# Depthwise-convolution taps for every fourth feature tile moved from the Pool engine to the Vector engine, with the semaphores and Pool set-up around them

A Trainium2 kernel in raw Bass, reviewed for correctness before it was run.

## The reference

~~~python
import math
import jax, jax.numpy as jnp
from jax import lax
import numpy as np
D_MODEL = 1024
BATCH = 1
SEQ = 256
DEPTH = 1
SSD_EXPAND = 2
D_INNER = SSD_EXPAND * D_MODEL
SSD_HEAD_DIM = 64
SSD_HEADS = D_INNER // SSD_HEAD_DIM
SSD_GROUPS = 8
SSD_STATE = 128
SSD_CONV = 5
SSD_CHUNK = 128
CONV_DIM = D_INNER + 2 * SSD_GROUPS * SSD_STATE
ATTN_HEAD_DIM = 64
ATTN_Q_HEADS = D_MODEL // ATTN_HEAD_DIM
ATTN_KV_HEADS = 4
ATTN_WIDTH = ATTN_Q_HEADS * ATTN_HEAD_DIM
KV_WIDTH = ATTN_KV_HEADS * ATTN_HEAD_DIM
WINDOW = 128
BLOCK = 128
N_BUCKETS = 32
MAX_DISTANCE = 128
D_FF = 4 * D_MODEL
EPS = 1e-6
IN_SPLITS = (D_INNER, CONV_DIM, 2 * SSD_HEADS, ATTN_WIDTH, KV_WIDTH, KV_WIDTH, 2 * D_MODEL)
N_IN = sum(IN_SPLITS)
def rmsnorm(x, g):
    xf = x.astype(jnp.float32)
    y = xf * lax.rsqrt(jnp.mean(xf * xf, axis=-1, keepdims=True) + EPS)
    return (y * g.astype(jnp.float32)).astype(x.dtype)
def split_cols(t, sizes):
    idx, acc = [], 0
    for s in sizes[:-1]:
        acc += s
        idx.append(acc)
    return jnp.split(t, idx, axis=-1)
def depthwise_conv(u, w, b):
    pad = (SSD_CONV - 1) // 2
    y = lax.conv_general_dilated(u, w.astype(u.dtype), window_strides=(1,), padding=[(pad, pad)],
                                 dimension_numbers=('NWC', 'WIO', 'NWC'),
                                 feature_group_count=u.shape[-1])
    return y + b.astype(u.dtype)
def segsum_exp(a):
    cs = jnp.cumsum(a, axis=-1)
    diff = cs[..., :, None] - cs[..., None, :]
    L = a.shape[-1]
    mask = jnp.tril(jnp.ones((L, L), dtype=bool))
    return jnp.exp(jnp.where(mask, diff, -jnp.inf))
def ssd_scan(x, dt, a, b, c):
    Bsz, S, G, R, P = x.shape
    N = b.shape[-1]
    nc, L = S // SSD_CHUNK, SSD_CHUNK
    x = x.reshape(Bsz, nc, L, G, R, P)
    dt = dt.reshape(Bsz, nc, L, G, R)
    b = b.reshape(Bsz, nc, L, G, N)
    c = c.reshape(Bsz, nc, L, G, N)
    a_dt = jnp.moveaxis(dt * a, 2, -1)
    a_cs = jnp.cumsum(a_dt, axis=-1)
    xdt = x * dt[..., None]
    decay = segsum_exp(a_dt)
    cb = jnp.einsum('bclgn,bcsgn->bcgls', c, b)
    y_diag = jnp.einsum('bcgls,bcgrls,bcsgrp->bclgrp', cb, decay, xdt)
    decay_states = jnp.exp(a_cs[..., -1:] - a_cs)
    states = jnp.einsum('bclgn,bcgrl,bclgrp->bcgrpn', b, decay_states, xdt)
    chunk_decay = jnp.exp(a_cs[..., -1])
    def step(h, inp):
        st, dec = inp
        return h * dec[..., None, None] + st, h
    h0 = jnp.zeros((Bsz, G, R, P, N), x.dtype)
    _, prev = lax.scan(step, h0, (jnp.moveaxis(states, 1, 0), jnp.moveaxis(chunk_decay, 1, 0)))
    prev = jnp.moveaxis(prev, 0, 1)
    y_off = jnp.einsum('bclgn,bcgrpn,bcgrl->bclgrp', c, prev, jnp.exp(a_cs))
    return (y_diag + y_off).reshape(Bsz, S, G, R, P)
def gated_rmsnorm(y, z, w):
    u = y * jax.nn.silu(z.astype(jnp.float32))
    ug = u.reshape(u.shape[:-1] + (SSD_GROUPS, D_INNER // SSD_GROUPS))
    ug = ug * lax.rsqrt(jnp.mean(ug * ug, axis=-1, keepdims=True) + EPS)
    return ug.reshape(u.shape) * w.astype(jnp.float32)
def ssd_branch(z, xbc, dt_raw, conv_w, conv_b, dt_bias, a_log, d_skip, norm_w, w_out):
    Bsz, S = z.shape[:2]
    G, R, P, N = SSD_GROUPS, SSD_HEADS // SSD_GROUPS, SSD_HEAD_DIM, SSD_STATE
    xbc = jax.nn.silu(depthwise_conv(xbc, conv_w, conv_b))
    xs, bs, cs = split_cols(xbc, (D_INNER, G * N, G * N))
    xs = xs.astype(jnp.float32).reshape(Bsz, S, G, R, P)
    bs = bs.astype(jnp.float32).reshape(Bsz, S, G, N)
    cs = cs.astype(jnp.float32).reshape(Bsz, S, G, N)
    dt = jax.nn.softplus(dt_raw.astype(jnp.float32).reshape(Bsz, S, 2, G, R)
                         + dt_bias.astype(jnp.float32).reshape(2, G, R))
    a = -jnp.exp(a_log.astype(jnp.float32)).reshape(2, G, R)
    y_fwd = ssd_scan(xs, dt[:, :, 0], a[0], bs, cs)
    fl = lambda t: jnp.flip(t, axis=1)
    y_bwd = fl(ssd_scan(fl(xs), fl(dt[:, :, 1]), a[1], fl(bs), fl(cs)))
    y = y_fwd + y_bwd + xs * d_skip.astype(jnp.float32).reshape(G, R, 1)
    y = gated_rmsnorm(y.reshape(Bsz, S, D_INNER), z, norm_w)
    return y.astype(z.dtype) @ w_out
def t5_bucket(rel):
    nb = N_BUCKETS // 2
    max_exact = nb // 2
    ret = jnp.where(rel > 0, nb, 0)
    n = jnp.abs(rel)
    nf = jnp.maximum(n, 1).astype(jnp.float32)
    large = max_exact + (jnp.log(nf / max_exact) / math.log(MAX_DISTANCE / max_exact)
                         * (nb - max_exact)).astype(jnp.int32)
    large = jnp.minimum(large, nb - 1)
    return ret + jnp.where(n < max_exact, n, large)
def window_attention(q, k, v, sink, rel_table):
    Bsz, S = q.shape[:2]
    nb = S // BLOCK
    rep = ATTN_Q_HEADS // ATTN_KV_HEADS
    qb = q.reshape(Bsz, nb, BLOCK, ATTN_KV_HEADS, rep, ATTN_HEAD_DIM)
    def band(t):
        t = t.reshape(Bsz, S, ATTN_KV_HEADS, ATTN_HEAD_DIM)
        t = jnp.pad(t, ((0, 0), (BLOCK, BLOCK), (0, 0), (0, 0)))
        t = t.reshape(Bsz, nb + 2, BLOCK, ATTN_KV_HEADS, ATTN_HEAD_DIM)
        return jnp.concatenate([t[:, :-2], t[:, 1:-1], t[:, 2:]], axis=2)
    kb, vb = band(k), band(v)
    logits = jnp.einsum('bnqgrd,bnkgd->bngrqk', qb, kb).astype(jnp.float32) * (ATTN_HEAD_DIM ** -0.5)
    i = jnp.arange(BLOCK)[:, None]
    j = jnp.arange(3 * BLOCK)[None, :]
    rel = j - BLOCK - i
    bias = rel_table[t5_bucket(rel)].astype(jnp.float32)
    bias = jnp.transpose(bias, (2, 0, 1)).reshape(ATTN_KV_HEADS, rep, BLOCK, 3 * BLOCK)
    kpos = jnp.arange(nb)[:, None] * BLOCK + j - BLOCK
    valid = (jnp.abs(rel) <= WINDOW)[None] & ((kpos >= 0) & (kpos < S))[:, None, :]
    logits = jnp.where(valid[None, :, None, None], logits + bias, -jnp.inf)
    sink_l = sink.astype(jnp.float32).reshape(1, 1, ATTN_KV_HEADS, rep, 1, 1)
    m = jnp.maximum(jnp.max(logits, axis=-1, keepdims=True), sink_l)
    p = jnp.exp(logits - m)
    p = p / (jnp.sum(p, axis=-1, keepdims=True) + jnp.exp(sink_l - m))
    out = jnp.einsum('bngrqk,bnkgd->bnqgrd', p.astype(v.dtype), vb)
    return out.reshape(Bsz, S, ATTN_WIDTH)
def first_inputs(seed: int = 0) -> dict:
    key = jax.random.key(seed)
    ks = jax.random.split(key, 24)
    f32 = jnp.float32
    nrm = lambda k, shape, s: jax.random.normal(k, shape, f32) * s
    gain = lambda k, shape: 1.0 + 0.05 * jax.random.normal(k, shape, f32)
    dt0 = jnp.exp(jax.random.uniform(ks[10], (DEPTH, 2, SSD_HEADS), f32, math.log(1e-3), math.log(1e-1)))
    return {
        'x': jax.random.normal(ks[0], (BATCH, SEQ, D_MODEL), f32),
        'pre_mix_norm': gain(ks[1], (DEPTH, D_MODEL)),
        'w_in': nrm(ks[2], (DEPTH, D_MODEL, N_IN), D_MODEL ** -0.5),
        'b_gate': nrm(ks[3], (DEPTH, 2 * D_MODEL), 0.1),
        'conv_w': nrm(ks[4], (DEPTH, SSD_CONV, 1, CONV_DIM), SSD_CONV ** -0.5),
        'conv_b': nrm(ks[5], (DEPTH, CONV_DIM), 0.02),
        'dt_bias': dt0 + jnp.log(-jnp.expm1(-dt0)),
        'a_log': jnp.log(jax.random.uniform(ks[6], (DEPTH, 2, SSD_HEADS), f32, 1.0, 16.0)),
        'd_skip': gain(ks[7], (DEPTH, SSD_HEADS)),
        'ssd_norm': gain(ks[8], (DEPTH, D_INNER)),
        'w_ssd_out': nrm(ks[9], (DEPTH, D_INNER, D_MODEL), D_INNER ** -0.5),
        'attn_sink': nrm(ks[11], (DEPTH, ATTN_Q_HEADS), 0.5),
        'rel_bias_table': nrm(ks[12], (N_BUCKETS, ATTN_Q_HEADS), 0.5),
        'w_attn_out': nrm(ks[13], (DEPTH, ATTN_WIDTH, D_MODEL), ATTN_WIDTH ** -0.5),
        'w_o': nrm(ks[14], (DEPTH, D_MODEL, D_MODEL), D_MODEL ** -0.5),
        'post_mix_norm': gain(ks[15], (DEPTH, D_MODEL)),
        'pre_mlp_norm': gain(ks[16], (DEPTH, D_MODEL)),
        'w_mlp_in': nrm(ks[17], (DEPTH, D_MODEL, D_FF), D_MODEL ** -0.5),
        'w_mlp_out': nrm(ks[18], (DEPTH, D_FF, D_MODEL), D_FF ** -0.5),
        'post_mlp_norm': gain(ks[19], (DEPTH, D_MODEL)),
    }
def first_block(x, pre_mix_norm, w_in, b_gate, conv_w, conv_b, dt_bias, a_log, d_skip, ssd_norm,
              w_ssd_out, attn_sink, rel_bias_table, w_attn_out, w_o, post_mix_norm,
              pre_mlp_norm, w_mlp_in, w_mlp_out, post_mlp_norm):
    for l in range(DEPTH):
        h = rmsnorm(x, pre_mix_norm[l])
        proj = h @ w_in[l]
        z, xbc, dt_raw, q, k, v, gates = split_cols(proj, IN_SPLITS)
        y_ssd = ssd_branch(z, xbc, dt_raw, conv_w[l], conv_b[l], dt_bias[l], a_log[l],
                           d_skip[l], ssd_norm[l], w_ssd_out[l])
        y_attn = window_attention(q, k, v, attn_sink[l], rel_bias_table) @ w_attn_out[l]
        g = jax.nn.sigmoid((gates + b_gate[l]).astype(jnp.float32)).astype(x.dtype)
        g_ssd, g_attn = g[..., :D_MODEL], g[..., D_MODEL:]
        mixed = (g_ssd * y_ssd + g_attn * y_attn) @ w_o[l]
        x = x + rmsnorm(mixed, post_mix_norm[l])
        h = rmsnorm(x, pre_mlp_norm[l])
        f = jnp.square(jax.nn.relu(h @ w_mlp_in[l])) @ w_mlp_out[l]
        x = x + rmsnorm(f, post_mlp_norm[l])
    return x
GRID_W = 64
N_HEADS = 8
HEAD_DIM = 64
ATTN_WIDTH_2 = N_HEADS * HEAD_DIM
CONV_WIDTH = D_MODEL // 2
CONV_K = 3
WIN_ROWS_MAX = 8
WIN_COLS = 16
Q_COL_BLOCK = 16
KEY_COL_SPAN = 32
D_FF_2 = 4 * D_MODEL
NEG_INF = -1e30
PROJ_SPLITS = [ATTN_WIDTH_2, ATTN_WIDTH_2, ATTN_WIDTH_2, CONV_WIDTH, CONV_WIDTH, CONV_WIDTH, D_MODEL]
PROJ_WIDTH = 3 * ATTN_WIDTH_2 + 3 * CONV_WIDTH + 2 * D_MODEL
def rms_norm(x, g):
    xf = x.astype(jnp.float32)
    xf = xf * lax.rsqrt(jnp.mean(xf * xf, axis=-1, keepdims=True) + EPS)
    return xf.astype(x.dtype) * g
def _na_indices(rows):
    kr = min(WIN_ROWS_MAX, rows)
    r = np.arange(rows)
    row_start = np.clip(r - kr // 2, 0, rows - kr)
    key_rows = row_start[:, None] + np.arange(kr)[None, :]
    rel_r = key_rows - r[:, None] + WIN_ROWS_MAX - 1
    ncb = GRID_W // Q_COL_BLOCK
    j = np.arange(ncb)
    cb_start = np.clip(j * Q_COL_BLOCK - WIN_COLS // 2, 0, GRID_W - KEY_COL_SPAN)
    key_cols = cb_start[:, None] + np.arange(KEY_COL_SPAN)[None, :]
    q_cols = j[:, None] * Q_COL_BLOCK + np.arange(Q_COL_BLOCK)[None, :]
    win_start = np.clip(q_cols - WIN_COLS // 2, 0, GRID_W - WIN_COLS)
    kc = key_cols[:, None, :]
    col_mask = (kc >= win_start[..., None]) & (kc < win_start[..., None] + WIN_COLS)
    rel_c = np.clip(kc - q_cols[..., None] + WIN_COLS - 1, 0, 2 * WIN_COLS - 2)
    key_tok = key_rows[:, None, :, None] * GRID_W + key_cols[None, :, None, :]
    key_tok = key_tok.reshape(rows, ncb, kr * KEY_COL_SPAN).astype(np.int32)
    mask = np.broadcast_to(col_mask[:, :, None, :], (ncb, Q_COL_BLOCK, kr, KEY_COL_SPAN))
    mask = mask.reshape(ncb, Q_COL_BLOCK, kr * KEY_COL_SPAN)
    return kr, key_tok, rel_r.astype(np.int32), rel_c.astype(np.int32), mask
def neighbourhood_attention(q, k, v, rpb):
    B, S, H, dh = q.shape
    rows = S // GRID_W
    kr, key_tok, rel_r, rel_c, mask = _na_indices(rows)
    ncb = GRID_W // Q_COL_BLOCK
    qb = q.reshape(B, rows, ncb, Q_COL_BLOCK, H, dh)
    kb = k[:, key_tok]
    vb = v[:, key_tok]
    s = jnp.einsum('brjqhd,brjkhd->bhrjqk', qb, kb).astype(jnp.float32) * (dh ** -0.5)
    bias = rpb[:, rel_r[:, None, None, :, None], rel_c[None, :, :, None, :]]
    bias = bias.reshape(H, rows, ncb, Q_COL_BLOCK, kr * KEY_COL_SPAN).astype(jnp.float32)
    s = jnp.where(jnp.asarray(mask), s + bias[None], NEG_INF)
    p = jax.nn.softmax(s, axis=-1).astype(v.dtype)
    o = jnp.einsum('bhrjqk,brjkhd->brjqhd', p, vb)
    return o.reshape(B, S, H * dh)
def short_gated_conv(cb, cc, ch, w):
    z = cc * ch
    zp = jnp.pad(z, ((0, 0), (1, 1), (0, 0)))
    conv = zp[:, :-2] * w[0] + zp[:, 1:-1] * w[1] + zp[:, 2:] * w[2]
    return cb * conv
def second_inputs(seed: int = 0) -> dict:
    key = jax.random.key(seed)
    ks = jax.random.split(key, 16)
    f32 = jnp.float32
    def nrm(k, shape, scale):
        return jax.random.normal(k, shape, f32) * scale
    return {
        "x": nrm(ks[0], (BATCH, SEQ, D_MODEL), 1.0),
        "norm1_g": 1.0 + nrm(ks[1], (DEPTH, D_MODEL), 0.02),
        "w_in": nrm(ks[2], (DEPTH, D_MODEL, PROJ_WIDTH), D_MODEL ** -0.5),
        "q_norm_g": 1.0 + nrm(ks[3], (DEPTH, HEAD_DIM), 0.02),
        "k_norm_g": 1.0 + nrm(ks[4], (DEPTH, HEAD_DIM), 0.02),
        "rpb": nrm(ks[5], (DEPTH, N_HEADS, 2 * WIN_ROWS_MAX - 1, 2 * WIN_COLS - 1), 0.5),
        "conv_w": nrm(ks[6], (DEPTH, CONV_K, CONV_WIDTH), CONV_K ** -0.5),
        "w_attn_branch": nrm(ks[7], (DEPTH, ATTN_WIDTH_2, D_MODEL), ATTN_WIDTH_2 ** -0.5),
        "w_conv_branch": nrm(ks[8], (DEPTH, CONV_WIDTH, D_MODEL), CONV_WIDTH ** -0.5),
        "w_o": nrm(ks[9], (DEPTH, D_MODEL, D_MODEL), D_MODEL ** -0.5),
        "norm2_g": 1.0 + nrm(ks[10], (DEPTH, D_MODEL), 0.02),
        "w_mlp_in": nrm(ks[11], (DEPTH, D_MODEL, D_FF_2), D_MODEL ** -0.5),
        "w_mlp_out": nrm(ks[12], (DEPTH, D_FF_2, D_MODEL), D_FF_2 ** -0.5),
    }
def second_block(x, norm1_g, w_in, q_norm_g, k_norm_g, rpb, conv_w, w_attn_branch,
              w_conv_branch, w_o, norm2_g, w_mlp_in, w_mlp_out):
    B, S, _ = x.shape
    split_pts = [int(p) for p in np.cumsum(PROJ_SPLITS)]
    for l in range(DEPTH):
        u = rms_norm(x, norm1_g[l])
        proj = u @ w_in[l]
        q, k, v, cb, cc, ch, ga, gb = jnp.split(proj, split_pts, axis=-1)
        q = rms_norm(q.reshape(B, S, N_HEADS, HEAD_DIM), q_norm_g[l])
        k = rms_norm(k.reshape(B, S, N_HEADS, HEAD_DIM), k_norm_g[l])
        v = v.reshape(B, S, N_HEADS, HEAD_DIM)
        y_a = neighbourhood_attention(q, k, v, rpb[l]) @ w_attn_branch[l]
        y_b = short_gated_conv(cb, cc, ch, conv_w[l]) @ w_conv_branch[l]
        merged = jax.nn.sigmoid(ga) * y_a + jax.nn.sigmoid(gb) * y_b
        x = x + merged @ w_o[l]
        h = rms_norm(x, norm2_g[l]) @ w_mlp_in[l]
        x = x + jnp.square(jax.nn.relu(h)) @ w_mlp_out[l]
    return x
def setup_inputs(seed=0):
    out = dict(first_inputs(seed))
    for name, value in second_inputs(seed + 1).items():
        if name != "x":
            out[name + "_2"] = value
    return out
def reference(
    x, pre_mix_norm, w_in, b_gate, conv_w, conv_b, dt_bias, a_log, d_skip, ssd_norm, w_ssd_out,
    attn_sink, rel_bias_table, w_attn_out, w_o, post_mix_norm, pre_mlp_norm, w_mlp_in,
    w_mlp_out, post_mlp_norm, norm1_g_2, w_in_2, q_norm_g_2, k_norm_g_2, rpb_2, conv_w_2,
    w_attn_branch_2, w_conv_branch_2, w_o_2, norm2_g_2, w_mlp_in_2, w_mlp_out_2,
):
    x = first_block(
        x, pre_mix_norm, w_in, b_gate, conv_w, conv_b, dt_bias, a_log, d_skip, ssd_norm,
        w_ssd_out, attn_sink, rel_bias_table, w_attn_out, w_o, post_mix_norm, pre_mlp_norm,
        w_mlp_in, w_mlp_out, post_mlp_norm,
    )
    return second_block(
        x, norm1_g_2, w_in_2, q_norm_g_2, k_norm_g_2, rpb_2, conv_w_2, w_attn_branch_2,
        w_conv_branch_2, w_o_2, norm2_g_2, w_mlp_in_2, w_mlp_out_2,
    )
_drawn_inputs = setup_inputs
def setup_inputs(seed=0):
    import zlib
    import numpy as np
    out = dict(_drawn_inputs(seed))
    spreads = {}
    factors = {'attn_sink': 8.0,
     'norm1_g_2': 4.884,
     'q_norm_g_2': 64.0,
     'k_norm_g_2': 64.0,
     'norm2_g_2': 35.408,
     'rpb_2': 8.0}
    for name, (base, spread) in spreads.items():
        noise = np.random.default_rng([zlib.crc32(name.encode()), seed]).standard_normal(out[name].shape)
        drawn = base * np.exp(spread * noise) if base else spread * noise
        out[name] = __import__('jax').numpy.asarray(drawn.astype(out[name].dtype))
    for name, factor in factors.items():
        out[name] = (out[name] * factor).astype(out[name].dtype)
    return out
~~~

## The kernel before

This version passed the check below.

Parts that the change does not touch are left out, as marked.

~~~python
import math
from contextlib import ExitStack
import concourse.bass as bass
from concourse import mybir
F32 = mybir.dt.float32
F32R = mybir.dt.float32r
I32 = mybir.dt.int32
ALU = mybir.AluOpType
ACT = mybir.ActivationFunctionType
AX_X = mybir.AxisListType.X
P = 128
TOK = 256
RT = TOK // P
D = 1024
EPS = 1e-6
NEG = -1e30
D_INNER = 2048
HEADS = 32
GROUPS = 8
PER_GROUP = HEADS // GROUPS
GW = D_INNER // GROUPS
CONV_TAPS = 5
XBC = 4096
XBC_CHUNKS = XBC // 512
PAD = 2
XROW = TOK + 2 * PAD
Q_HEADS = 16
HD = 64
COL_Z, COL_XBC, COL_DT, COL_Q, COL_KV, COL_GATE = 0, 2048, 6144, 6208, 7232, 7744
BIAS_W = 3 * P
REL_W = 512
LOG1P_TERMS = 8
HEADS2 = 8
RPB_ROWS, RPB_COLS = 15, 31
GRID_W = 64
XROW2 = TOK + 2
RAW_RING = 3
SPLIT_RING = 3
AHEAD = 2
PIECE = 2048
S_Q = 0
S_DT = 4
S_KV = 5
S_XBC = 7
S_Z = 23
S_GATE = 31
S_AO = 39
S_SO = 43
S_WO = 51
S_MI = 55
S_MO = 71
# ... lines 52 to 63 left out
SLOTS = 147
PARAMS = [
# ... lines 66 to 69 left out
PARAM_AT = {}
for _name, _width in PARAMS:
    PARAM_AT[_name] = (sum(w for n, w in PARAMS[:len(PARAM_AT)]), _width)
PARAM_COLS = sum(w for _, w in PARAMS)
FIRST_PARAMS = P + 32
STRETCHES = [
# ... lines 76 to 96 left out
def build(nc, w_stream, w_dt, x_in, params_in, table_in, onehot_in, gate_bias_in, post_in, rpb_in,
# ... lines 98 to 100 left out
    with ctx:
# ... lines 102 to 108 left out
        def param(name):
            first, width = PARAM_AT[name]
            return params[:, first:first + width]
        ident = param("ident")
        flip = param("flip")
        tri = param("tri").rearrange("p (m k) -> p m k", m=4)
        gain = param("gain").rearrange("p (n k) -> p n k", n=4)
        ssd_gain = param("ssd_gain")
        conv_w = param("conv_w").rearrange("p (t k) -> p t k", t=CONV_TAPS)
        conv_b = param("conv_b")
        conv_w2 = param("conv_w2").rearrange("p (t k) -> p t k", t=3)
# ... lines 120 to 141 left out
        hstat = scratch("hstat", [P, 3, 2 * RT * HEADS2])
        y_off = scratch("y_off", [P, RT, GW])
        junk = at("junk", [P, GW], 157760)
        assert top[0] <= 83968, top[0]
# ... lines 146 to 152 left out
        btok = at("btok", [P, RT, 1024], 133120)
        conv_in = [at(f"conv_in{i}", [P, 4, XROW], 141376 + 8256 * i) for i in range(2)]
        conv_acc = [at(f"conv_acc{i}", [P, 4, TOK], 141376 + 8256 * i + 4160) for i in range(2)]
        xtok = at("xtok", [P, RT, D_INNER], 159584)
        dtw = at("dtw", [P, 6, RT, 2 * HEADS], 159584)
# ... lines 158 to 175 left out
        ndt = at("ndt", [P, RT, 2 * HEADS], 158272)
        unit = at("unit", [P, P], 158784, F32R)
        adt_wide = at("adt_wide", [P, 4, 4, HEADS], 175968)
        ndt_wide = at("ndt_wide", [P, 4, 4, HEADS], 184160)
# ... lines 180 to 202 left out
        logit2 = [at(f"logit2_{i}", [P, 4, TOK], 161856 + 4096 * i) for i in range(2)]
        prob_t2 = [at(f"prob_t2_{i}", [P, RT, 4, P], 170048 + 4096 * i) for i in range(2)]
        bias2 = at("bias2", [P, RT, HEADS2, TOK], 178240)
        gates2 = at("gates2", [P, RT, 2 * D], 194624)
        o2_hi = at("o2_hi", [P, 4, TOK], 108544, F32R)
        o2_lo = at("o2_lo", [P, 4, TOK], 112640, F32R)
        scale_wide = at("scale_wide", [P, RT, P], 198656)
        scale_row = at("scale_row", [P, 2, TOK], 199680)
        ps = ctx.enter_context(nc.psum_tensor("ps", [P, 8, 512], F32))
        def sem(name):
            return ctx.enter_context(nc.semaphore(name))
        landed = [sem(f"piece_landed{i}") for i in range(RAW_RING)]
        hi_ready, lo_ready, piece_done = sem("hi_ready"), sem("lo_ready"), sem("piece_done")
        filled = [sem(f"bank_filled{b}") for b in range(8)]
        drained = [sem(f"bank_drained{b}") for b in range(8)]
        act_chain, dve_chain = sem("act_chain"), sem("dve_chain")
        x_landed = [sem(f"x_landed{r}") for r in range(RT)]
        first_params_landed, params_landed, rel_landed = (
            sem("first_params_landed"), sem("params_landed"), sem("rel_landed"))
        row_one, rel_saved, bias1_landed = sem("row_one"), sem("rel_saved"), sem("bias1_landed")
        pads_zero, a_ready = sem("pads_zero"), sem("a_ready")
        ssq_ready, meansq_ready, root_ready = sem("ssq_ready"), sem("meansq_ready"), sem("root_ready")
        hn_ready, turned_hi, x_ready = sem("hn_ready"), sem("turned_hi"), sem("x_ready")
        dt_neg, dt_exp, adt_ready, state_scaled = sem("dt_neg"), sem("dt_exp"), sem("adt_ready"), sem("state_scaled")
        negmax_ready, exp_ready, prob_ready, ot_hi_ready = (
            sem("negmax_ready"), sem("exp_ready"), sem("prob_ready"), sem("ot_hi_ready"))
        conv_tap0, conv_tapped, conv_silu = sem("conv_tap0"), sem("conv_tapped"), sem("conv_silu")
        conv_tapped_too, inverse_ready, ndt_ready = sem("conv_tapped_too"), sem("inverse_ready"), sem("ndt_ready")
        decay_scaled, far_ready, x_state_ready = sem("decay_scaled"), sem("far_ready"), sem("x_state_ready")
        pool_chain = sem("pool_chain")
        adt_wide_ready, cum_hi_ready, tables_ready, cum_s_ready = (
            sem("adt_wide_ready"), sem("cum_hi_ready"), sem("tables_ready"), sem("cum_s_ready"))
        gated, gsq_ready, gmean_ready, groot_ready, y_normed = (
            sem("gated"), sem("gsq_ready"), sem("gmean_ready"), sem("groot_ready"), sem("y_normed"))
        gate_bias_landed, gate_bias_rest, gate_ready = (
            sem("gate_bias_landed"), sem("gate_bias_rest"), sem("gate_ready"))
        mixed_ready, post_landed = sem("mixed_ready"), sem("post_landed")
        square_ready, ff_hi_ready, ff_ready = (
            sem("square_ready"), sem("ff_hi_ready"), sem("ff_ready"))
        bias2_landed, bias2_masked = sem("bias2_landed"), sem("bias2_masked")
        hsum_ready, hmean_ready, hroot_ready, qk_normed = (
            sem("hsum_ready"), sem("hmean_ready"), sem("hroot_ready"), sem("qk_normed"))
        tap2_ready, conv2_ready, co_hi_ready, co_ready = (
            sem("tap2_ready"), sem("conv2_ready"), sem("co_hi_ready"), sem("co_ready"))
        scale_ready, wide_ready = sem("scale_ready"), sem("wide_ready")
        out_saved = sem("out_saved")
        uses, fills, where = [0] * 8, [0] * 8, {}
        def ready(eng, key):
            eng.wait_ge(*where[key][2])
        def emptied(eng, key):
            eng.wait_ge(drained[where[key][0]], where[key][1] + 1)
        def drain_of(key):
            return drained[where[key][0]], 1
        def bank(key):
            return where[key][0]
        block = ctx.enter_context(nc.Block())
        @block.tensor
        def _(pe):
            def claim(key, b):
                if uses[b]:
                    pe.wait_ge(drained[b], uses[b])
                where[key] = [b, uses[b], None]
                uses[b] += 1
            def fill_of(key):
# ... lines 267 to 283 left out
            def stream_hi_first(s):
                name, form, chunk, part, opens, closes = slots[s]
                hi, lo = w_hi[s % SPLIT_RING], w_lo[s % SPLIT_RING]
                turned_first, key = hi_first[name]
# ... lines 288 to 296 left out
                def product(o, act, w, kt, tokens, cols, first, last):
                    k, c = 4 * part + kt, slice(kt * 512 + cols.start, kt * 512 + cols.stop)
                    a, b = act[:, k, tokens], w[:, c]
                    return pe.matmul(o, a if form == "tok" else b, b if form == "tok" else a, start=first, stop=last,
                                     skip_group_check=True)
                for kt in range(4):
                    if kt % 2 == 0:
                        pe.wait_ge(turned_hi, turned_first + 2 * part + kt // 2 + 1)
                    for h, lead, o, tokens, cols in regions:
                        product(o, ht_hi, hi, kt, tokens, cols, opens and lead and kt == 0, False)
                        product(o, ht_hi, lo, kt, tokens, cols, False, False)
                emptied(pe, (key, 2 * part)), emptied(pe, (key, 2 * part + 1))
                for h, lead, o, tokens, cols in regions:
                    for kt in range(4):
# ... lines 311 to 314 left out
                if closes:
                    where[(name, chunk, 1)][2] = (piece_done, s + 1)
                    pair[0] ^= 1
            def stream(s, between=None):
                name, form, chunk, part, opens, closes = slots[s]
                hi, lo = w_hi[s % SPLIT_RING], w_lo[s % SPLIT_RING]
                pe.wait_ge(lo_ready, s + 1)
# ... lines 322 to 324 left out
                if form == "acc":
                    a_hi, a_lo = gathered[name]
                    tiles = [(n, r) for r in range(RT) for n in range(2)] if closes else \
                        [(n, r) for n in range(2) for r in range(RT)]
                    if name in hi_first and part == 0:
                        turned_first, key = hi_first[name]
                        for n, r in tiles:
# ... lines 332 to 347 left out
                    for n, r in tiles:
# ... lines 349 to 351 left out
                        for kt in range(2):
                            k = 2 * part + kt
                            cols = slice(kt * 1024 + n * 512, kt * 1024 + n * 512 + 512)
                            ins = three(ps[:, b, :], a_hi[:, k, r * P:r * P + P],
# ... lines 356 to 563 left out
            for s in range(SLOTS):
# ... lines 565 to 573 left out
                if name in ("mo", "mo2"):
                    pe.wait_ge(ff_ready, part + 1 + (16 if name == "mo2" else 0))
                if name == "ab2" and opens:
                    emptied(pe, ("a2o", 3))
# ... lines 578 to 580 left out
                if s == 0:
                    pe.wait_ge(params_landed, 16)
                    pe.wait_ge(rel_landed, 32)
                    pe.wait_ge(row_one, 1)
# ... lines 585 to 662 left out
        def _(sp):
# ... lines 664 to 666 left out
            for s in range(SLOTS):
# ... lines 668 to 674 left out
                if s == 1:
                    sp.dma_start(params[:, FIRST_PARAMS:], params_in[:, FIRST_PARAMS:]).then_inc(params_landed, 16)
            for r in range(RT):
                for n in range(2):
# ... lines 679 to 685 left out
        def _(act):
# ... lines 687 to 782 left out
            for s in range(SLOTS):
                if s + AHEAD < SLOTS:
                    split_hi(s + AHEAD)
                name, form, chunk, part, opens, closes = slots[s]
                if s == 0:
                    ready(act, "rel")
                    act.activation(rel_row[:, :], ps[0:Q_HEADS, 4, :], ACT.Copy).then_inc(*drain_of("rel"))
                if s == 1:
                    act.wait_ge(params_landed, 16)
                    act.activation(a_pos[:, :], param("a_log"), ACT.Exp).then_inc(a_ready, 1)
                if name == "q" and closes:
                    for half in range(2):
                        ready(act, ("q", chunk, half))
                        f = 4 * chunk + 2 * half
                        act.activation(q_t[:, f:f + 2, ::-1],
                                       ps[:, bank(("q", chunk, half)), :].rearrange("p (a b) -> p a b", a=2),
                                       ACT.Copy).then_inc(*drain_of(("q", chunk, half)))
                if name == "kv" and closes:
                    for half, dest in enumerate((k_t, v_tok)):
                        ready(act, ("kv", 0, half))
                        act.activation(dest[:, :, :],
                                       ps[:, bank(("kv", 0, half)), :].rearrange("p (a b) -> p a b", a=2),
                                       ACT.Copy).then_inc(*drain_of(("kv", 0, half)))
                if s == S_DT + 1:
                    act.wait_ge(dt_neg, 1)
                    act.activation(dtw[:, 2], dtw[:, 1], ACT.Exp).then_inc(dt_exp, 1)
                if s >= 11 and (s - 11) % 2 == 0 and (s - 11) // 2 < 8:
                    c = (s - 11) // 2
                    act.wait_ge(conv_tapped, 3 * (c + 1))
                    act.wait_ge(conv_tapped_too, c + 1)
                    if c == 4:
                        ready(act, ("a1o", 7))
                    dest = conv_acc[c % 2][:, :, :] if c < 4 else bc[:, 4 * (c - 4):4 * (c - 4) + 4, :]
                    act.activation(dest, conv_acc[c % 2][:, :, :], ACT.Silu).then_inc(conv_silu, 1)
                if 0 <= s - 10 < 8 and s % 2:
                    values_hi(s - 10)
                if s >= 11 and (s - 11) % 2 == 0 and (s - 11) // 2 < 6:
                    c = (s - 11) // 2
                    ready(act, ("turn", c, 0))
                    if c == 0:
                        act.wait_ge(ndt_ready, 1)
                    dest = xtok[:, 0, c * 512:c * 512 + 512] if c < 4 else \
                        btok[:, 0, (c - 4) * 512:(c - 4) * 512 + 512]
                    act.activation(dest, ps[:, 4, :], ACT.Copy).then_inc(*drain_of(("turn", c, 0)))
                if s == 9:
                    ready(act, "sums")
                    act.activation(sums[:, :, :], ps[:, 7, 0:4 * HEADS].rearrange("p (a b) -> p a b", a=4),
                                   ACT.Exp).then_inc(*drain_of("sums"))
                if 0 <= s - 8 < 8:
                    exps(s - 8, logit1, 0, True)
                if name == "xbc" and closes:
                    c = chunk
                    k = c % 2
                    if c == 0:
                        act.wait_ge(pads_zero, 1)
                    if c >= 2:
                        act.wait_ge(conv_tapped, 3 * (c - 1))
                        act.wait_ge(conv_tapped_too, c - 1)
                        if c - 2 < 4:
                            ready(act, ("turn", c - 2, 1))
                    for half in range(2):
                        key = ("xbc", c, half)
                        ready(act, key)
                        act.activation(conv_in[k][:, 2 * half:2 * half + 2, PAD:PAD + TOK],
                                       ps[:, bank(key), :].rearrange("p (a b) -> p a b", a=2),
                                       ACT.Copy).then_inc(*drain_of(key))
                    if 0 <= s - 10 < 8:
                        values_hi(s - 10)
                    for i in range(4):
                        if i % 2 == 0:
                            emptied(act, ("xbc", c, i // 2))
                        f = 4 * c + i
                        act.activation(conv_acc[k][:, i, :], conv_in[k][:, i, PAD:PAD + TOK], ACT.Identity,
                                       scale=conv_w[:, 2, f:f + 1], bias=conv_b[:, f:f + 1]).then_inc(conv_tap0, 1)
                if 0 <= s - 9 < 8:
                    prob_out("a1", s - 9, 0, prob_t1)
                    prob_out("a1", s - 9, 1, prob_t1)
                if s == 18:
                    ready(act, "cum")
                    act.activation(cum_hi[:, :, :], ps[:, 5, :].rearrange("p (u l) -> p u l", u=4),
                                   ACT.Copy).then_inc(cum_hi_ready, 1)
                if 0 <= s - 28 < GROUPS:
                    g = s - 28
                    act.wait_ge(gated, g + 1)
                    for c in range(RT):
# ... lines 868 to 988 left out
        def _(dve):
# ... lines 990 to 1038 left out
            def post_norm(name, which):
                for r in range(RT):
# ... lines 1041 to 1057 left out
                    for n in range(2):
                        cols = slice(n * 512, n * 512 + 512)
                        emptied(dve, (name, n, r))
                        dve.scalar_tensor_tensor(x[:, r, cols], hn[:, r, cols], rstd[:, row],
                                                 x[:, r, cols], ALU.mult, ALU.add).then_inc(x_ready, 1)
            def add_residual(name):
                for r in range(RT):
# ... lines 1065 to 1074 left out
            def softmax_max(name, a, logit, bias, sink):
# ... lines 1076 to 1078 left out
                for half in range(2):
                    key = (name + "s", a, half)
                    ready(dve, key)
                    dve.scalar_tensor_tensor(logit[k][:, 2 * half:2 * half + 2, :],
                                             ps[:, 4 + half, :].rearrange("p (h j) -> p h j", h=2),
                                             HD ** -0.5, bias(half), ALU.mult,
                                             ALU.add).then_inc(*drain_of(key))
                emptied(dve, (name + "s", a, 0)), emptied(dve, (name + "s", a, 1))
                link(dve.tensor_reduce(soft[:, k, 0, :], logit[k][:, :, :], AX_X, ALU.max))
# ... lines 1088 to 1102 left out
            def softmax_divide(a, logit, first, sink):
# ... lines 1104 to 1108 left out
                if sink:
                    ins.then_inc(inverse_ready, 1)
                    return
                link(ins)
# ... lines 1113 to 1134 left out
            def minus_log_dt():
# ... lines 1136 to 1149 left out
                link(dve.scalar_tensor_tensor(p, p, 1.0, z, ALU.add, ALU.mult))
                dve.scalar_tensor_tensor(ndt[:, :, :], p, -2.0, f, ALU.mult, ALU.add).then_inc(ndt_ready, 1)
            def conv_taps(c, tiles):
                k = c % 2
                done = {}
                for n, tap in enumerate((0, 1, 3, 4)):
                    for i in tiles:
                        f = 4 * c + i
                        if n == 0:
                            dve.wait_ge(conv_tap0, 4 * c + i + 1)
                        else:
                            dve.wait_ge(dve_chain, done[i])
# ... lines 1162 to 1168 left out
                        else:
                            ins.then_inc(conv_tapped, 1)
            def per_head(values, count):
                return values.unsqueeze(2).to_broadcast([P, count, HD])
            def ssd_weigh(g, c):
                emptied(dve, ("decay", g, c, 0)), emptied(dve, ("decay", g, c, 1))
                w = decay[g % 2][c]
                link(dve.tensor_tensor(w[:, :, :], w[:, :, :], decay_back[c][:, :, :], ALU.add))
                if c == 0:
                    emptied(dve, ("cb", g))
# ... lines 1179 to 1181 left out
            def ssd_gate(g):
# ... lines 1183 to 1190 left out
                for i in range(RT):
                    ins = dve.tensor_tensor(y_off[:, i].rearrange("p (h d) -> p h d", h=PER_GROUP),
                                            ps[:, 7, i * GW:i * GW + GW].rearrange("p (h d) -> p h d", h=PER_GROUP),
                                            per_head(sums[:, i, 4 * g:4 * g + 4], 4), ALU.mult)
                ins.then_inc(*drain_of(("off", g)))
                dve.tensor_tensor(xtok[:, :, cols], ps[:, 4, :].rearrange("p (c f) -> p c f", c=2),
                                  xtok[:, :, cols], ALU.add).then_inc(*drain_of(("y", g)))
                emptied(dve, ("off", g))
                emptied(dve, ("y", g))
                link(dve.tensor_tensor(xtok[:, :, cols], xtok[:, :, cols], y_off[:, :, :], ALU.add))
                if g % 2 == 0:
                    emptied(dve, ("z", g // 2, 0)), emptied(dve, ("z", g // 2, 1))
                dve.tensor_tensor(xtok[:, :, cols], xtok[:, :, cols], zg[:, :, cols],
                                  ALU.mult).then_inc(gated, 1)
            def decay_tables():
                dve.wait_ge(cum_hi_ready, 1)
                dve.tensor_tensor(cum_lo[:, :, :], ps[:, 5, :].rearrange("p (u l) -> p u l", u=4),
                                  cum_hi[:, :, :].bitcast(F32), ALU.subtract).then_inc(*drain_of("cum"))
                link(dve.tensor_scalar(cum_sign[:, :, :], cum_hi[:, :, :].bitcast(F32), quad[:, 0:1], None, ALU.mult))
                emptied(dve, "cum")
                link(dve.scalar_tensor_tensor(cum[:, :, :], cum_lo[:, :, :], quad[:, 1:2], cum_sign[:, :, :],
                                              ALU.mult, ALU.add))
                for c in range(RT):
                    for j in range(PER_GROUP):
                        ins = dve.tensor_scalar(cum_l[c][:, :, j, :], cum[:, 2 * c:2 * c + 2, :],
                                                quad[:, 2 + j:3 + j], quad[:, 6 + j:7 + j], ALU.mult, ALU.add)
                ins.then_inc(tables_ready, 1)
            def feed_forward(name, c):
# ... lines 1219 to 1228 left out
            def mix(j, dest, first, second):
                for r in range(RT):
                    for n in range(2):
# ... lines 1232 to 1238 left out
                        emptied(dve, (first, n, r))
                        dve.tensor_tensor(a, a, b, ALU.add).then_inc(mixed_ready, 1)
            def gate_first(name, dest, half):
                for n in range(2):
# ... lines 1243 to 1252 left out
            for s in range(SLOTS):
                late = s in (S_WO - 1, S_MI - 1, S_Q2 - 1, S_WO2 - 1, S_MI2 - 1)
                if s + AHEAD < SLOTS and not late:
                    split_lo(s + AHEAD)
                name, form, chunk, part, opens, closes = slots[s]
                if s == 0:
                    dve.wait_ge(params_landed, 16)
                    dve.tensor_scalar(neg_sink[:, :], param("sink"), -1.0, None, ALU.mult)
                if s == S_DT:
                    ready(dve, "dt")
                    dve.tensor_copy(dt_feat[0:64, :], ps[0:64, bank("dt"), 0:TOK]).then_inc(*drain_of("dt"))
                if s == S_DT + 1:
                    ready(dve, "dt_turn")
                    for r in range(RT):
                        ins = dve.tensor_tensor(dtw[:, 0, r], ps[:, 6, r * 64:r * 64 + 64],
                                                param("dt_bias"), ALU.add)
                    ins.then_inc(*drain_of("dt_turn"))
                    emptied(dve, "dt_turn")
                    dve.scalar_tensor_tensor(dtw[:, 1], dtw[:, 0], -1.0, dtw[:, 0], ALU.mult,
                                             ALU.min).then_inc(dt_neg, 1)
                if s == S_DT + 2:
                    softplus()
                    minus_log_dt()
                if 0 <= s - 10 < 8:
                    values_lo(s - 10)
                if s >= 11 and (s - 11) % 2 == 0 and (s - 11) // 2 < 6:
                    c = (s - 11) // 2
                    ready(dve, ("turn", c, 1))
                    dest = xtok[:, 1, c * 512:c * 512 + 512] if c < 4 else \
                        btok[:, 1, (c - 4) * 512:(c - 4) * 512 + 512]
                    dve.tensor_copy(dest, ps[:, 5, :]).then_inc(*drain_of(("turn", c, 1)))
                if s >= 9 and (s - 9) % 2 == 0 and (s - 9) // 2 < 8:
                    conv_taps((s - 9) // 2, (0, 1))
                if s >= 10 and (s - 10) % 2 == 0 and (s - 10) // 2 < 8:
                    conv_taps((s - 10) // 2, (2,))
                if 0 <= s - 8 < 8:
                    softmax_divide(s - 8, logit1, 0, True)
                if 0 <= s - 7 < 8:
                    a = s - 7
                    r, u = a // 4, a % 4
                    head = 8 * (u // 2) + 2 * (u % 2)
                    if a == 0:
                        dve.wait_ge(bias1_landed, 16)
                    at0 = P * (1 - r)
                    softmax_max("a1", a, logit1,
                                lambda e: bias1[:, head + 4 * e:head + 4 * e + 2, at0:at0 + TOK],
                                neg_sink[:, 4 * u:4 * u + 4])
                if s == 10:
                    emptied(dve, "sums")
                    for i in range(2):
                        ins = dve.tensor_tensor(sums[:, 2 + i, :], sums[:, 2 + i, :],
                                                dt[:, 1 - i, (1 - i) * HEADS:(1 - i) * HEADS + HEADS], ALU.mult)
                    ins.then_inc(state_scaled, 1)
                if s == 16:
                    dve.tensor_copy(adt_wide[:, :, :, :], adt[:, :, :].rearrange("p c (d h) -> p (c d) h", d=2)
                                    .unsqueeze(2).to_broadcast([P, 4, 4, HEADS]))
                    dve.memset(ndt_wide[:, :, 0:2, :], 0.0)
                    dve.tensor_copy(ndt_wide[:, :, 2:4, :], ndt[:, :, :].rearrange("p c (d h) -> p (c d) h", d=2)
                                    .unsqueeze(2).to_broadcast([P, 4, 2, HEADS])).then_inc(adt_wide_ready, 1)
                if s == 18:
                    decay_tables()
                if 0 <= s - 26 < GROUPS:
# ... lines 1315 to 1319 left out
                if name == "gate" and closes:
# ... lines 1321 to 1324 left out
                    for r in range(RT):
                        key = ("gate", chunk, r)
                        ready(dve, key)
                        v = gates[:, r, chunk * 512:chunk * 512 + 512]
                        dve.tensor_tensor(v, ps[:, bank(key), :], v, ALU.add).then_inc(*drain_of(key))
                if s == 35:
                    dve.wait_ge(gsq_ready, 16)
# ... lines 1332 to 1334 left out
                    for g in range(GROUPS):
                        for c in range(RT):
                            v = xtok[:, c, g * GW:g * GW + GW]
                            ins = dve.tensor_scalar(v, v, gstat[:, 1, 2 * g + c:2 * g + c + 1], None, ALU.mult)
                        ins.then_inc(y_normed, 1)
                if 36 <= s < 40:
# ... lines 1341 to 1381 left out
                if name in ("q2", "k2") and closes:
                    part_of = 0 if name == "q2" else 1
                    for r in range(RT):
                        emptied(dve, (name, 0, r))
                        o = (2 * part_of + r) * HEADS2
                        dve.tensor_reduce(hstat[:, 0, o:o + HEADS2],
                                          ff_tmp[0][:, :].rearrange("p (h d) -> p h d", h=HEADS2), AX_X,
                                          ALU.add).then_inc(hsum_ready, 1)
                if s == S_K2 + 1:
                    dve.wait_ge(hsum_ready, 4)
# ... lines 1392 to 1408 left out
                if 0 <= s - 94 < 4:
# ... lines 1410 to 1413 left out
                    softmax_max("a2", a, logit2,
                                lambda half: bias2[:, r, 4 * g + half:4 * g + half + 3:2, :], None)
                if 0 <= s - 95 < 4:
                    softmax_divide(s - 95, logit2, 8, False)
# ... lines 1418 to 1427 left out
                if s == S_CH2 + 3:
                    for i in range(4):
                        dve.wait_ge(tap2_ready, i + 1)
                        for tap in (0, 2):
                            link(dve.scalar_tensor_tensor(acc2[:, i, :], z2[:, i, tap:tap + TOK],
                                                          conv_w2[:, tap, i:i + 1], acc2[:, i, :],
                                                          ALU.mult, ALU.add))
                    emptied(dve, ("cb2", 0, 0)), emptied(dve, ("cb2", 0, 1))
                    dve.tensor_tensor(acc2[:, :, :], acc2[:, :, :], cb2[:, :, :], ALU.mult).then_inc(conv2_ready, 1)
# ... lines 1437 to 1459 left out
        def _(pool):
# ... lines 1461 to 1469 left out
            for i in range(2):
                for edge in (0, PAD + TOK):
                    ins = pool.memset(conv_in[i][:, :, edge:edge + PAD], 0.0)
            ins.then_inc(pads_zero, 1)
            emptied(pool, "rel")
            pool.dma_start(rel_scratch, rel_row[:, :]).then_inc(rel_saved, 16)
            pool.wait_ge(rel_saved, 16)
            pool.dma_start(bias1[:, :, :], bass.AP(tensor=rel_scratch.tensor, offset=0,
                                                   ap=[[1, P], [REL_W, Q_HEADS], [1, BIAS_W]])
                           ).then_inc(bias1_landed, 16)
            def state_inputs(g):
                if g:
                    ready(pool, ("state", g - 1))
                for i in range(RT):
                    pool.tensor_tensor(x_state[:, i, :].rearrange("p (h d) -> p h d", h=4),
                                       xtok[:, 1 - i, g * GW:g * GW + GW].rearrange("p (h d) -> p h d", h=4),
                                       sums[:, 2 + i, 4 * g:4 * g + 4].unsqueeze(2).to_broadcast([P, 4, HD]),
                                       ALU.mult).then_inc(x_state_ready, 1)
            def decay_rows(g):
                if g >= 2:
                    ready(pool, ("decay", g - 2, 1, 0))
                pool.tensor_scalar(cum_s[g % 2][:, :, :], cum[:, :, :], quad[:, 10 + g:11 + g],
                                   quad[:, 18 + g:19 + g], ALU.mult, ALU.add).then_inc(cum_s_ready, 1)
            def softmax_times(a):
                pool.wait_ge(inverse_ready, a + 1)
                k = a % 2
                pool.tensor_tensor(logit1[k][:, :, :], logit1[k][:, :, :],
                                   soft[:, k, 5, :].unsqueeze(2).to_broadcast([P, 4, TOK]),
                                   ALU.mult).then_inc(prob_ready, 1)
            def conv_taps(c):
                k, f, part = c % 2, 4 * c + 3, y_off[:, 0, :]
                pool.wait_ge(conv_tap0, 4 * c + 4)
                if c:
                    pool.wait_ge(conv_tapped_too, c)
                for tap in (0, 1, 3, 4):
                    link(pool.tensor_scalar(part, conv_in[k][:, 3, tap:tap + TOK], conv_w[:, tap, f:f + 1], None,
                                            ALU.mult))
                    ins = pool.tensor_tensor(conv_acc[k][:, 3, :], conv_acc[k][:, 3, :], part, ALU.add)
                    if tap < 4:
                        link(ins)
                ins.then_inc(conv_tapped_too, 1)
            pool.wait_ge(params_landed, 16)
            pool.tensor_copy(unit[:, :], ident)
            for s in range(8, 24):
                if s < 16:
                    softmax_times(s - 8)
                if s % 2:
                    conv_taps((s - 9) // 2)
                if s == 20:
                    pool.wait_ge(tables_ready, 1)
                    decay_rows(0)
            pool.wait_ge(conv_silu, 8)
            pool.tensor_scalar(far[:, :, :], tri[:, 2:4], NEG, None, ALU.mult).then_inc(far_ready, 1)
            pool.wait_ge(state_scaled, 1)
            for c in range(6):
                emptied(pool, ("turn", c, 0)), emptied(pool, ("turn", c, 1))
            for g in range(GROUPS):
                state_inputs(g)
                if g == 0:
                    for r in range(RT):
                        pool.dma_start(gates[:, r, 0:512], gate_bias_in[0:512].partition_broadcast(P)
                                       ).then_inc(gate_bias_landed, 16)
                if g + 1 < GROUPS:
                    decay_rows(g + 1)
            pool.wait_ge(cum_s_ready, GROUPS)
            ready(pool, ("decay", GROUPS - 1, 1, 0))
            for r in range(RT):
                pool.dma_start(gates[:, r, 512:], gate_bias_in[512:].partition_broadcast(P)
                               ).then_inc(gate_bias_rest, 16)
            pool.wait_ge(piece_done, S_SO)
            pool.dma_start(x[:, :, :], x_in.rearrange("(r p) n -> p r n", p=P)).then_inc(post_landed, 16)
            for i in range(2):
                pool.dma_start(g_post[:, i, :], post_in[i].partition_broadcast(P)).then_inc(post_landed, 16)
            pool.wait_ge(piece_done, S_Q2)
            for z in (0, 1 + TOK):
# ... lines 1545 to 1559 left out
            for r in range(RT):
                v = bias2[:, r, :, :].rearrange("p h (a b) -> p (h a) b", b=GRID_W)
                pool.tensor_tensor(v, v, mask2.unsqueeze(1).to_broadcast([P, 4 * HEADS2, GRID_W]),
                                   ALU.add).then_inc(bias2_masked, 1)
def packed(inputs):
    import numpy as np
# ... lines 1566 to 1594 left out
    at = np.arange(P)
    k, l = at[:, None], at[None, :]
    col = GRID_W - 1 - at % GRID_W
    first = np.clip(col - 8, 0, GRID_W - 16)[:, None]
    cols = np.arange(GRID_W)[None, :]
    par = {
        "ident": np.eye(P), "flip": np.eye(P)[::-1], "tri": np.concatenate([k <= l, k >= l, k > l, k < l], 1),
        "gain": np.concatenate([feat(f[n]) for n in ("pre_mix_norm", "pre_mlp_norm", "norm1_g_2", "norm2_g_2")], 1),
        "ssd_gain": feat(f["ssd_norm"]),
        "conv_w": f["conv_w"].reshape(CONV_TAPS, 32, P).transpose(2, 0, 1).reshape(P, -1),
        "conv_b": feat(f["conv_b"]),
        "conv_w2": f["conv_w_2"].reshape(3, 4, P).transpose(2, 0, 1).reshape(P, -1),
# ... lines 1607 to 1611 left out
    q, head = at // HEADS, at % HEADS
    place = head[:, None] % PER_GROUP == np.arange(PER_GROUP)[None]
    group = head[:, None] // PER_GROUP == np.arange(GROUPS)[None]
    upper = (q < 2)[:, None]
    par["quad"] = np.concatenate([np.choose(q, [1, 0, -1, 0])[:, None], np.choose(q, [0, 1, 0, -1])[:, None],
                                  place & upper, place & ~upper, group & ~upper, group & upper], 1)
    params = np.concatenate([np.asarray(par[n], np.float32).reshape(P, w) for n, w in PARAMS], 1)
# ... lines 1619 to 1630 left out
def kernel(**inputs):
# ... lines 1632 to 1637 left out
    args = [nc.dram_tensor(k, v.shape, _mybir.dt.from_np(v.dtype), kind="ExternalInput").ap()
            for k, v in arrays.items()]
    rel_scratch = nc.dram_tensor("rel_scratch", (Q_HEADS, REL_W), F32, kind="Internal").ap()
    out = nc.dram_tensor("out_y", (TOK, D), F32, kind="ExternalOutput").ap()
# ... lines 1642 to 1645 left out
~~~

## The change

The five-tap convolution of the first block handled three of each chunk's four feature tiles on the Vector engine and the fourth on Pool. This version gives all four to the Vector engine, as pairs (0, 1) and (2, 3). `conv_tapped` then counts four per chunk and `conv_tapped_too` goes away. Pool keeps the softmax multiply, the decay rows, the state inputs and the DMAs, so its two-instruction-per-tap sequence no longer shares SBUF interfaces with the Vector engine.

~~~diff
--- before.py
+++ after.py
@@ -226,9 +226,9 @@
         dt_neg, dt_exp, adt_ready, state_scaled = sem("dt_neg"), sem("dt_exp"), sem("adt_ready"), sem("state_scaled")
         negmax_ready, exp_ready, prob_ready, ot_hi_ready = (
             sem("negmax_ready"), sem("exp_ready"), sem("prob_ready"), sem("ot_hi_ready"))
         conv_tap0, conv_tapped, conv_silu = sem("conv_tap0"), sem("conv_tapped"), sem("conv_silu")
-        conv_tapped_too, inverse_ready, ndt_ready = sem("conv_tapped_too"), sem("inverse_ready"), sem("ndt_ready")
+        inverse_ready, ndt_ready = sem("inverse_ready"), sem("ndt_ready")
         decay_scaled, far_ready, x_state_ready = sem("decay_scaled"), sem("far_ready"), sem("x_state_ready")
         pool_chain = sem("pool_chain")
         adt_wide_ready, cum_hi_ready, tables_ready, cum_s_ready = (
             sem("adt_wide_ready"), sem("cum_hi_ready"), sem("tables_ready"), sem("cum_s_ready"))
@@ -807,10 +807,9 @@
                     act.wait_ge(dt_neg, 1)
                     act.activation(dtw[:, 2], dtw[:, 1], ACT.Exp).then_inc(dt_exp, 1)
                 if s >= 11 and (s - 11) % 2 == 0 and (s - 11) // 2 < 8:
                     c = (s - 11) // 2
-                    act.wait_ge(conv_tapped, 3 * (c + 1))
-                    act.wait_ge(conv_tapped_too, c + 1)
+                    act.wait_ge(conv_tapped, 4 * (c + 1))
                     if c == 4:
                         ready(act, ("a1o", 7))
                     dest = conv_acc[c % 2][:, :, :] if c < 4 else bc[:, 4 * (c - 4):4 * (c - 4) + 4, :]
                     act.activation(dest, conv_acc[c % 2][:, :, :], ACT.Silu).then_inc(conv_silu, 1)
@@ -835,10 +834,9 @@
                     k = c % 2
                     if c == 0:
                         act.wait_ge(pads_zero, 1)
                     if c >= 2:
-                        act.wait_ge(conv_tapped, 3 * (c - 1))
-                        act.wait_ge(conv_tapped_too, c - 1)
+                        act.wait_ge(conv_tapped, 4 * (c - 1))
                         if c - 2 < 4:
                             ready(act, ("turn", c - 2, 1))
                     for half in range(2):
                         key = ("xbc", c, half)
@@ -1283,9 +1281,9 @@
                     dve.tensor_copy(dest, ps[:, 5, :]).then_inc(*drain_of(("turn", c, 1)))
                 if s >= 9 and (s - 9) % 2 == 0 and (s - 9) // 2 < 8:
                     conv_taps((s - 9) // 2, (0, 1))
                 if s >= 10 and (s - 10) % 2 == 0 and (s - 10) // 2 < 8:
-                    conv_taps((s - 10) // 2, (2,))
+                    conv_taps((s - 10) // 2, (2, 3))
                 if 0 <= s - 8 < 8:
                     softmax_divide(s - 8, logit1, 0, True)
                 if 0 <= s - 7 < 8:
                     a = s - 7
@@ -1495,27 +1493,11 @@
                 k = a % 2
                 pool.tensor_tensor(logit1[k][:, :, :], logit1[k][:, :, :],
                                    soft[:, k, 5, :].unsqueeze(2).to_broadcast([P, 4, TOK]),
                                    ALU.mult).then_inc(prob_ready, 1)
-            def conv_taps(c):
-                k, f, part = c % 2, 4 * c + 3, y_off[:, 0, :]
-                pool.wait_ge(conv_tap0, 4 * c + 4)
-                if c:
-                    pool.wait_ge(conv_tapped_too, c)
-                for tap in (0, 1, 3, 4):
-                    link(pool.tensor_scalar(part, conv_in[k][:, 3, tap:tap + TOK], conv_w[:, tap, f:f + 1], None,
-                                            ALU.mult))
-                    ins = pool.tensor_tensor(conv_acc[k][:, 3, :], conv_acc[k][:, 3, :], part, ALU.add)
-                    if tap < 4:
-                        link(ins)
-                ins.then_inc(conv_tapped_too, 1)
-            pool.wait_ge(params_landed, 16)
-            pool.tensor_copy(unit[:, :], ident)
             for s in range(8, 24):
                 if s < 16:
                     softmax_times(s - 8)
-                if s % 2:
-                    conv_taps((s - 9) // 2)
                 if s == 20:
                     pool.wait_ge(tables_ready, 1)
                     decay_rows(0)
             pool.wait_ge(conv_silu, 8)
~~~

## The check

The check is the build for the chip, then a run in the instruction-level simulator with its race detector on. The run must end, and the outputs must be finite and agree with the reference within bounds. The ways it can end:

A. it passes
B. a data race: two accesses to the same memory (SBUF, PSUM or DRAM) that nothing orders, a PSUM bank conflict among them
C. a semaphore race: a wait that different increments can meet, or an increment or clear that is not ordered with a wait and can change what the wait sees
D. deadlock or hang: instructions wait on each other for ever, whether the build finds the cycle, the simulator stops, or the run times out
E. NaN or inf turns up in an output or on the way
F. wrong values: finite, but they differ from the reference by more than the check allows
G. a read of memory that was never written or still holds another tile's data, or an access out of bounds
H. the build refuses the kernel: no space, an operand or instruction that the hardware rules do not allow, or a check of the builder such as low-precision accumulation
I. the chip stops the program with an error

## The review, before the run

**Tap counts.** DVE now runs `conv_taps(c, (0, 1))` at s = 9+2c and `conv_taps(c, (2, 3))` at s = 10+2c. Each tile's last tap does `ins.then_inc(conv_tapped, 1)`, so a chunk adds 4 and eight chunks add 32.
- ACT's Silu at s = 11+2c waits for `4 * (c + 1)`. That is 4 at c = 0 and 32 at c = 7.
- The refill of `conv_in[k]` waits for `4 * (c - 1)`, which covers chunks 0 to c-2. These include all the earlier users of that buffer.
- DVE is now the only incrementer, so no wait can be met by a mix of engines.

**Deadlock.** Chunk c closes on ACT at s = 8+2c with four `conv_tap0` increments. DVE needs 4c+4 at s = 10+2c. ACT's refill for chunk c, at slot 8+2c, needs DVE's slot 6+2c. No cycle appears, and the pair form already ran for (0, 1).

**conv_in and conv_acc.** Tile 3 is written by ACT and released by `conv_tap0`, like tiles 0 to 2. The pads reach DVE through `pads_zero`, then ACT, then `conv_tap0`. `conv_acc` reuse keeps `ready(act, ("turn", c - 2, 1))`. Safe.

**y_off.** Pool no longer borrows `y_off[:, 0, :]` as `part`. Only the SSD gating use remains in view. Safe.

**Numerics.** Tile 3 changes from separate multiply and add instructions to the Vector form used for the other tiles. That is harmless.

**Pool's lost wait on `params_landed`.** `far` still reads `tri`. Before it, `pool.wait_ge(conv_silu, 8)` follows ACT, which waited for `params_landed` at s = 1. `decay_rows` reads `quad` behind `tables_ready`. `softmax_times` follows DVE, which waited at s = 0. The transitive order holds.

**Pool's lost write of `unit`.** The deletion runs past the convolution and also removes `pool.tensor_copy(unit[:, :], ident)`. No added line writes `unit`, yet `unit = at("unit", [P, P], 158784, F32R)` remains. It is a float32r copy of the identity, which suits one operand of a matmul.

The likely reader is the SSD decay product, which would add the `far` mask (`tri[:, 2:4]` times -1e30) through an identity matmul. The PE code is not shown, so this is an inference. It fits the old order: `unit` has no semaphore of its own, and it was written on Pool ahead of `far_ready`, which PE can wait for. After the change `far_ready` still fires, so PE does not hang; it reads an operand nobody filled.

**What those bytes hold.** `unit` spans 158784 to 159296.
- `conv_acc[1]` starts at 153792 and ends at 157888.
- `ndt` spans 158272 to 158784.
- `junk` spans 157760 to 158784.
- `xtok` and `dtw` start at 159584.

No visible overlay covers the range, so it probably still holds the simulator's NaN fill when decay group 0 runs. If the simulator does not name the unwritten read, NaN passes through the product into PSUM and then the exponential. A hidden early overlay there would instead leave finite garbage in those bytes. A pass needs `unit` to be dead or written in a part not shown. A retained declaration beside a deleted sole visible writer makes that unlikely.

The place that deserves the least trust is the removed initialisation of `unit`.

Chances: A 6%, B 2%, C 1%, D 2%, E 23%, F 8%, G 54%, H 4%, I 0%.

Forecast: G.

## The result

The version read memory that it had not written, or went out of bounds.

~~~text
RuntimeError: Attempt to read data for sbuf tensor unit_111 (id: 68) accessed memory that's uninitialized
~~~

## The repair

A later version passed the same check. Against the failing version:

~~~diff
--- before.py
+++ after.py
@@ -1488,18 +1488,20 @@
                     ready(pool, ("decay", g - 2, 1, 0))
                 pool.tensor_scalar(cum_s[g % 2][:, :, :], cum[:, :, :], quad[:, 10 + g:11 + g],
                                    quad[:, 18 + g:19 + g], ALU.mult, ALU.add).then_inc(cum_s_ready, 1)
             def softmax_times(a):
                 pool.wait_ge(inverse_ready, a + 1)
                 k = a % 2
                 pool.tensor_tensor(logit1[k][:, :, :], logit1[k][:, :, :],
                                    soft[:, k, 5, :].unsqueeze(2).to_broadcast([P, 4, TOK]),
                                    ALU.mult).then_inc(prob_ready, 1)
+            pool.wait_ge(params_landed, 16)
+            pool.tensor_copy(unit[:, :], ident)
             for s in range(8, 24):
                 if s < 16:
                     softmax_times(s - 8)
                 if s == 20:
                     pool.wait_ge(tables_ready, 1)
                     decay_rows(0)
             pool.wait_ge(conv_silu, 8)
             pool.tensor_scalar(far[:, :, :], tri[:, 2:4], NEG, None, ALU.mult).then_inc(far_ready, 1)
             pool.wait_ge(state_scaled, 1)
~~~

## Why

**The fault.** The change moves the fourth feature tile's taps to the Vector engine and deletes Pool's `conv_taps`. The deletion runs two lines past that function and also takes:

`pool.wait_ge(params_landed, 16)`
`pool.tensor_copy(unit[:, :], ident)`

These are not part of the convolution. The second fills `unit`, a float32r copy of the identity, and is the only write of `unit` in the code printed. No added line fills `unit`. Its declaration stays: `unit = at("unit", [P, P], 158784, F32R)`.

**How the message comes about.** The tensor occupies 128 × 4 = 512 bytes per partition, from 158784 to 159296. The visible neighbours do not reach into it:
- `ndt` covers 158272 to 158784.
- `junk` ends at 158784.
- `conv_acc[1]` ends at 157888.
- `xtok` and `dtw` begin at 159584.

With the copy gone, no write to that range can be seen in the code printed, though the addresses of some tensors are left out. An instruction still reads `unit`, and the simulator stops on bytes that were never written: `Attempt to read data for sbuf tensor unit_111 (id: 68) accessed memory that's uninitialized`. The message names the tensor, so the buffer is not in doubt.

Nothing makes a consumer wait in vain. `unit` has no semaphore of its own, and the copy incremented none. Pool's later increments, `far_ready` among them, are still in the program, so nothing shown would hold the run up before the read.

**The repair.** It puts the same two lines back, now after `softmax_times` and before `for s in range(8, 24):`. That is the old place in Pool's program, without the convolution function before it. The `tensor_copy` cures the fault: it gives `unit` its real contents and does not merely quiet the checker. The `wait_ge` comes back with it. `ident` is a slice of `params`, which is filled by DMA, but the increment of `params_landed` that is shown belongs to the DMA of `params[:, FIRST_PARAMS:]`, and the lines that place `ident` within `params` are left out, so the code printed does not show that this wait is the one that covers `ident`.

The rest of the change stays in the version that passed. That covers the pair `(2, 3)`, the waits `4 * (c + 1)` and `4 * (c - 1)`, and the removal of `conv_tapped_too`. None of these has anything to do with the failure, and the passing run covers them.

**What is not settled.** The message does not name the reading instruction. A matmul that adds the `far` mask to the decay tables through the identity is an inference from the float32r dtype and from the copy standing ahead of `far_ready`. The repair restores both lines together, so no run shows whether the copy without the wait would pass (not run).

## On a chip

It would do harm: on a chip the reader would take whatever bytes lie in that part of SBUF in place of the identity, and its result would be wrong unless those bytes happened to hold the identity already, most likely without any error. The missing write rests on the code; nothing shown says what SBUF holds at that moment or that the chip would report the read.

## The review in hindsight

The review was right in both letter and cause. The deciding step was to read the deleted block line by line and not as one function: "The deletion runs past the convolution and also removes `pool.tensor_copy(unit[:, :], ident)`." It then noted that no added line writes `unit`, that the declaration remains, and that no visible overlay covers 158784 to 159296. That last step speaks for an unwritten read over leftover finite data, as far as the printed addresses go, and the tool's word "uninitialized" agrees with it.

Its picture of the reader, an identity matmul adding `far`, was marked as an inference and stays one, because the message names only the tensor. The clearance of the tap counts and of `conv_in` is borne out by the repaired version, which keeps them and passes. The clearance of the lost `params_landed` wait was argued through other semaphores.

## What to carry to other kernels

When a change deletes a helper, list every statement in the removed block, and for each buffer written there look for another writer and for any remaining declaration or reader. Set-up lines that stand next to the helper can serve a different part of the kernel. A write that increments no semaphore can vanish without making anything hang, so balanced wait counts do not show that every buffer is still filled.
